# A change to a kernel

A Trainium2 kernel in raw Bass. Each change is traced through the code before it is run; then its result is given, and at the end why.

## The inputs

From the reference program:

~~~python
D_MODEL = 1024
BATCH = 1
SEQ = 512
DEPTH = 1
DA_HEADS = 8
DA_DH = 64
DA_QK = DA_HEADS * 2 * DA_DH
DA_V = DA_HEADS * 2 * DA_DH
DA_QBLOCK = 128
ROPE_THETA = 10000.0
GDN_HEADS = 8
GDN_DK = 128
GDN_DV = 128
GDN_QK = GDN_HEADS * GDN_DK
GDN_VW = GDN_HEADS * GDN_DV
GDN_CONV_DIM = 2 * GDN_QK + GDN_VW
CONV_K = 5
GDN_CHUNK = 64
N_EXPERTS = 16
EXPERT_FF = 2048
CAP_FACTOR = 2
NORM_EPS = 1e-6
IN_WIDTH = 2 * DA_QK + DA_V + GDN_CONV_DIM + GDN_VW + 4 * GDN_HEADS + 2 * D_MODEL
CHUNK = 64
BAND_PREV = 8
BAND = (BAND_PREV + 1) * CHUNK
REL_CLIP = 256
N_REL = REL_CLIP + CHUNK
W_A = D_MODEL // 2
HEAD_A = 64
H_A = W_A // HEAD_A
W_B = D_MODEL // 2
HEAD_B = 64
H_B = W_B // HEAD_B
DECAY_LORA = 64
A_LORA = 64
GATE_LORA = 128
D_FF = 4 * D_MODEL
ATT_COLS = 3 * W_A
RWKV_COLS = 3 * W_B + DECAY_LORA + A_LORA + GATE_LORA
GATE_COLS = 2 * D_MODEL
IN_COLS = ATT_COLS + RWKV_COLS + GATE_COLS
RMS_EPS = 1e-6
GN_EPS = HEAD_B * 1e-5
NEG_INF = -1e30
def setup_inputs(seed=0):
    out = dict(first_inputs(seed))
    for name, value in second_inputs(seed + 1).items():
        if name != "x":
            out[name + "_2"] = value
    return out
def setup_inputs(seed=0):
    import zlib
    import numpy as np
    out = dict(_drawn_inputs(seed))
    spreads = {}
    factors = {'gdn_norm_w': 3.597,
     'lambda_q1': 3.628,
     'lambda_k1': 8.0,
     'subln_w': 2.994,
     'norm2_w': 2.814,
     'lambda_k2': 2.856}
    for name, (base, spread) in spreads.items():
        noise = np.random.default_rng([zlib.crc32(name.encode()), seed]).standard_normal(out[name].shape)
        drawn = base * np.exp(spread * noise) if base else spread * noise
        out[name] = __import__('jax').numpy.asarray(drawn.astype(out[name].dtype))
    for name, factor in factors.items():
        out[name] = (out[name] * factor).astype(out[name].dtype)
    return out
~~~

## The kernel

This version passes the check below. Parts that the changes do not touch are left out, as marked.

~~~python
import math
from contextlib import ExitStack
import numpy as np
import concourse.bass as bass
from concourse import mybir
F32 = mybir.dt.float32
F32R = mybir.dt.float32r
ALU = mybir.AluOpType
ACT = mybir.ActivationFunctionType
AX = mybir.AxisListType
P = 128
T = 512
# ... lines 13 to 18 left out
HG = 4
# ... lines 20 to 39 left out
HALF = 16
# ... lines 41 to 99 left out
CHAINS = (
# ... lines 101 to 130 left out
    "gd_gram 16, r_proj 14",
# ... lines 132 to 154 left out
    "at_exp 64, iv_c32_1 16, mo_tanh 32, pn1_ln 1",
    "at_pt 32, iv_c16_1 2, mo_y 32, pn1_r 1",
    "an_sq 4, iv_rows1 16, mo_selt 16, pn1_sq 4",
# ... lines 158 to 164 stand in the diff
    "gn_r 2, t_sq 4",
    "gn_back 16, t_ln 4",
    "gd_eg 4, t_rn 4",
# ... lines 168 to 183 left out
    "lam_diff 2, iv_diag1 12, b_o 8",
    "ab_copied 1, iv_lt1 2, r_pads 1",
    "ab_t 2, iv_zero1 4, r_halves 5",
# ... lines 187 to 193 stand in the diff
    "at_max 32, gd_rows1 32, ro_aff 1",
    "at_negmax 32, gd_erows1 32, ro_round 9",
    "at_rcp 32, ro_top 8",
    "at_coef 32, ro_mask 4",
    "at_pd 32, ro_slot 1",
    "at_o 8, ro_pos 2",
# ... lines 200 to 206 stand in the diff
    "gn_scaled 16, mo_s 32",
# ... lines 208 to 214 stand in the diff
    "sc_kdv1 6, t_hats 8",
    "sc_state0 6, u_masked 32",
    "sc_state1 6, s_state 6",
# ... lines 218 to 249 left out
M_DYN = M_HI + 2 * SLOT
M_END = M_DYN + 29696
def build_program(nc, a):
    ctx = ExitStack()
    with ctx:
        sbuf_at = (nc.sbuf_base + 127) // 128 * 128
        S = nc.alloc_sbuf_tensor_at("S", [P, M_END], F32, offset=sbuf_at)
        PS = ctx.enter_context(nc.psum_tensor("PS", [P, 8, 512], F32))
        sems = {}
        def sem(name):
            first = CHAIN_OF.get(name, (name, 0))[0]
            if first not in sems:
                sems[first] = ctx.enter_context(nc.semaphore(first))
            return sems[first]
        def count(name, value):
            return sem(name), value + CHAIN_OF.get(name, (name, 0))[1]
        def at(off, *shape):
            n = 1
            for s in shape:
                n *= s
            v = S[:, off:off + n]
            if len(shape) == 2:
                v = v.rearrange("p (a b) -> p a b", a=shape[0])
            elif len(shape) == 3:
                v = v.rearrange("p (a b c) -> p a b c", a=shape[0], b=shape[1])
            return v
# ... lines 276 to 297 left out
        def grid(v, k):
            return v.rearrange("p (a b) -> p a b", a=k)
# ... lines 300 to 303 left out
        eps = small(1)
# ... lines 305 to 312 left out
        half_conv = small(24 * 5)
# ... lines 314 to 327 left out
        rnorm = small(8, TC)
        rnorm_l = small(8, TC)
# ... lines 330 to 348 left out
        for gr in range(2):
# ... lines 350 to 384 left out
        def split_act(act, name):
# ... lines 386 to 392 left out
            act.activation(r32(WH[k % 2]), slot_of(name), ACT.Copy).then_inc(sem("w_high"), 1)
# ... lines 394 to 405 left out
        def norm_act(act, tag, ready, weight):
# ... lines 407 to 415 left out
            act.activation(lnv, ss, ACT.Ln, bias=eps, scale=1.0 / D).then_inc(sem(tag + "_ln"), 1)
            act.wait_ge(*count(tag + "_ln", 1))
            act.activation(rs, lnv, ACT.Exp, scale=-0.5).then_inc(sem(tag + "_r"), 1)
            for dc in range(DC):
                act.wait_ge(*count(tag + "_tp", dc + 1))
                out = HT[:, dc, :] if tag == "n2" else r32(HT[:, dc, :])
                act.activation(out, PS[:, dc % 2, :], ACT.Copy, scale=vec(weight, dc)).then_inc(sem(tag + "_ht"), 1)
# ... lines 423 to 486 left out
        A_SCALE = 64 ** -0.5
# ... lines 488 to 582 left out
        def attention_act(act):
            for p in range(16):
# ... lines 585 to 590 left out
                act.activation(qk_raw[:, p % 2, :], PS[:, p % 2, :], ACT.Copy).then_inc(sem("qk_raw"), 1)
# ... lines 592 to 600 left out
            act.activation(lam_e, lam_e, ACT.Exp).then_inc(sem("lam_exp"), 1)
            act.wait_ge(*count("ab_abs", 1))
            act.activation(nexp_a, row("a_log"), ACT.Exp).then_inc(sem("ab_exp"), 1)
            act.activation(tmp16b, tmp16, ACT.Exp, scale=-1.0).then_inc(sem("ab_exp"), 1)
            act.wait_ge(*count("ab_exp", 2))
            act.activation(tmp16b, tmp16b, ACT.Ln, bias=1.0).then_inc(sem("ab_ln"), 1)
            act.activation(BETA, ab[:, :, 16:32], ACT.Tanh, scale=0.5).then_inc(sem("ab_ln"), 1)
            act.wait_ge(*count("ab_gc", 1))
            act.activation(NEG_EG, GC, ACT.Exp).then_inc(sem("ab_decays"), 1)
            act.activation(GL, GLAST, ACT.Exp).then_inc(sem("ab_decays"), 1)
            act.wait_ge(*count("ab_kd", 2))
            act.activation(KD, KD, ACT.Exp).then_inc(sem("ab_decays"), 1)
            def exps(i):
# ... lines 614 to 616 left out
                for t in range(2):
                    act.activation(pr[:, i % 2, t, :], PS[:, 2 * (i % 2) + t, :], ACT.Exp,
                                   bias=nmx[:, i % 4, t:t + 1], scale=A_SCALE,
                                   accum_out=sums[:, i, t:t + 1]).then_inc(sem("at_exp"), 1)
            def copy_turned(i):
# ... lines 622 to 624 left out
                act.activation(pT[:, i % 2, :], PS[:, 4 + i % 2, :], ACT.Copy).then_inc(sem("at_pt"), 1)
            for s in range(A_STEPS + 2):
                if s < A_STEPS:
                    exps(s)
                if s == 1:
                    act.wait_ge(*count("ab_turned", 1))
                    act.activation(GCT[0:64, :], PS[0:64, 4, 192:320], ACT.Copy).then_inc(sem("ab_rows"), 1)
# ... lines 632 to 637 left out
            act.activation(oln, oss, ACT.Ln, bias=eps, scale=1.0 / P).then_inc(sem("an_ln"), 1)
            act.wait_ge(*count("an_ln", 1))
            act.activation(ors, oln, ACT.Exp, scale=-0.5).then_inc(sem("an_r"), 1)
            act.wait_ge(*count("prepared", 4))
            for h in range(AH):
                act.wait_ge(*count("an_turned", h + 1))
                act.activation(OT[:, h, :], PS[:, h % 2, :], ACT.Copy, scale=sub_scaled).then_inc(sem("an_ot"), 1)
        def prepare_dve(dve):
            dve.memset(eps, EPS).then_inc(sem("eps_set"), 1)
            dve.wait_ge(*count("small_in", 48))
            dve.tensor_scalar(half_conv, vec("conv", 0, 120), 0.5, None, ALU.mult).then_inc(sem("prepared"), 1)
# ... lines 649 to 654 left out
        def attention_dve(dve):
# ... lines 656 to 675 left out
            dve.tensor_copy(ab, grid(PS[:, 4, 0:128], TC)).then_inc(sem("ab_copied"), 1)
# ... lines 677 to 689 left out
            dve.tensor_copy(GC[:, 0, :, :], cum[:, 0, :, 0:8]).then_inc(sem("ab_gcc"), 1)
            dve.tensor_copy(GC[:, 1, :, :], cum[:, 1, :, 8:16]).then_inc(sem("ab_gcc"), 1)
            dve.wait_ge(*count("ab_gcc", 2))
# ... lines 693 to 719 left out
            def output(h):
                dve.wait_ge(*count("at_pv", TC * (h + 1)))
                dve.tensor_tensor(OA[:, :, h * P:(h + 1) * P], grid(PS[:, 6 + h % 2, :], TC),
# ... lines 723 to 737 left out
            for tc in range(TC):
                o = grid(OA[:, tc, :], AH)
                dve.tensor_tensor(o, o, spread(ors[:, tc, :], P), ALU.mult).then_inc(sem("an_scaled"), 1)
        RAW = at(M_DYN, 12, T)
        TOK = at(M_DYN + 6144, 12, T)
        XTD = [at(M_DYN + 12288 + 2048 * d, HG, T) for d in range(2)]
        QKD = [at(M_DYN + 16384 + 2048 * d, HG, T) for d in range(2)]
        G0 = M_DYN + 20480
        OG = at(M_X, GH, T)
        SC = [dict(S=at(G0 + 2048 * d, T), R=at(G0 + 2048 * d + 512, T), VN=at(G0 + 2048 * d + 1024, T),
# ... lines 748 to 754 stand in the diff
            return bass.AP(gct_dram.tensor, (8 * d + HG * gr) * TC * P, [[0, P], [1, HG * TC * P]])
        def decayed(d):
            return (TOK[:, 0:HG, :], RAW[:, 8:12, :])[d]
# ... lines 758 to 761 left out
        def flat(t):
            return t.rearrange("p u s -> p (u s)")
        def blocks(t):
# ... lines 765 to 772 stand in the diff
                         4 * d, d == 0) for d in range(2)]
        SELECT = XTD[1]
        def select_rows(t):
            return t.rearrange("p u i -> p (u i)").rearrange("p (r m) -> p r m", r=HALF)
        def write_select(pool, t):
            return pool.tensor_copy(select_rows(t).rearrange("p r (b j) -> p r b j", b=8),
                                    ident.rearrange("p (b r) -> p r b", r=HALF).unsqueeze(3)
                                    .to_broadcast([P, HALF, 8, HALF]))
# ... lines 781 to 788 left out
        def inv_rows_pe(pe, w, n, sel, p):
            l, b = w["l"], w["bank"] + p % 2
# ... lines 791 to 795 left out
            for i, r in enumerate(steps_of(w)[2 * p:2 * p + 2]):
                mm = pe.matmul(PS[:, b, 256 * i:256 * i + 256], sel[:, r, :], w["C16"].rearrange("p u s -> p (u s)"),
# ... lines 798 to 802 left out
        def inv_u4_pe(pe, w, n):
            l, b = w["l"], w["bank"]
            pe.wait_ge(*count(f"iv_lt{l}", n + 1))
            pe.wait_ge(*count(f"iv_wide{l}", 3 * (n + 1)))
            for u in range(16):
                mm = pe.matmul(PS[:, b, 32 * u:32 * u + 32], blocks(w["LT"])[:, u, :], w["X16"][:, u, :], start=True, stop=True)
            mm.then_inc(sem(f"iv_mm{l}"), 1)
        def inv_x4_pe(pe, w, n):
            l, b = w["l"], w["bank"]
            s = slice(HALF, 2 * HALF) if w["forward"] else slice(0, HALF)
            pe.wait_ge(*count(f"iv_low{l}", 5 * n + 1))
            for k in range(4):
                q = quadrant(k)
                for u in range(16):
                    mm = pe.matmul(PS[q, b + k, HALF * u:HALF * u + HALF], w["U4"][q, u, :], w["XT32"][q, u, s],
                                   start=True, stop=True)
                mm.then_inc(sem(f"iv_mm{l}"), 1)
        def inv_u5_pe(pe, w, n):
            l, b = w["l"], w["bank"]
            pe.wait_ge(*count(f"iv_asm{l}", 10 * n + 5))
            for i, (src, dst) in enumerate(pairs_of(w)):
                for u in range(16):
                    mm = pe.matmul(PS[dst, b + i, 32 * u:32 * u + 32], units(w["PT"])[src, u // TC, u % TC, dst], w["X32"][src, u, :],
                                   start=True, stop=True)
            mm.then_inc(sem(f"iv_mm{l}"), 1)
        def inv_x5_pe(pe, w, n):
            l, b = w["l"], w["bank"]
            for i, (src, dst) in enumerate(pairs_of(w)):
                pe.wait_ge(*count(f"iv_low{l}", 5 * n + 2 + i))
                for u in range(16):
                    mm = pe.matmul(PS[src, b + 2 + i, 32 * u:32 * u + 32], w["U5"][dst, u, :], w["XT32"][dst, u, :],
                                   start=True, stop=True)
                mm.then_inc(sem(f"iv_mm{l}"), 1)
        def inv_u6_pe(pe, w, n):
            l, b = w["l"], w["bank"]
# ... lines 838 to 845 left out
        def inv_x6_pe(pe, w, n):
            l, b = w["l"], w["bank"]
# ... lines 848 to 856 left out
        def inv_corners_act(act, w, n):
            par = const("par")
            for k in range(4):
# ... lines 860 to 866 stand in the diff
            l = w["l"]
            act.wait_ge(*count(f"iv_mm{l}", 12 * n + 1))
            act.activation(w["U4"], grid(PS[:, w["bank"], :], 16), ACT.Copy).then_inc(sem(f"iv_low{l}"), 1)
        def inv_u5_act(act, w, n):
            l = w["l"]
            act.wait_ge(*count(f"iv_mm{l}", 12 * n + 6))
            for i, (src, dst) in enumerate(pairs_of(w)):
                act.activation(w["U5"][dst, :, :], grid(PS[dst, w["bank"] + i, :], 16), ACT.Copy).then_inc(sem(f"iv_low{l}"), 1)
        def inv_diag_act(act, w, n):
# ... lines 876 to 878 left out
            for i in range(2):
                q = quadrant(i if w["forward"] else 2 + i)
                act.activation(w["X64"][q, :, 32 * i:32 * i + 32], w["X32"][q, :, :], ACT.Copy).then_inc(sem(f"iv_diag{l}"), 1)
            for k in range(4):
                act.activation(blocks(w["XT"])[quadrant(k), :, quadrant(k)], w["XT32"][quadrant(k), :, :], ACT.Copy)\
                    .then_inc(sem(f"iv_diag{l}"), 1)
        def inv_u6_act(act, w, n):
            l, far = w["l"], far_half(w)
            for i in range(2):
                act.wait_ge(*count(f"iv_mm{l}", 12 * n + 9 + i))
                act.activation(w["U6"][far, 8 * i:8 * i + 8, :], grid(PS[far, w["bank"] + i, :], 8), ACT.Copy)\
                    .then_inc(sem(f"iv_low{l}"), 1)
        def inv_start_dve(dve, w, n):
            dve.tensor_copy(w["W"], every(const("eye16"), 16)).then_inc(sem(f"iv_step{w['l']}"), 1)
# ... lines 893 to 899 stand in the diff
            s = slice(r + 1, HALF) if w["forward"] else slice(0, r)
            m = s.stop - s.start
            if i % 2 == 0:
                dve.wait_ge(*count(f"iv_rows{l}", 8 * n + i // 2 + 1))
            dve.wait_ge(*count(f"iv_step{l}", 31 * n + 2 * i + 1))
            rows = grid(PS[:, w["bank"] + (i // 2) % 2, 256 * (i % 2):256 * (i % 2) + 256], 16)
            tmp = grid(w["tmp"][:, 0:16 * m], 16)
            dve.tensor_tensor(tmp, rows[:, :, s], w["W"][:, :, r:r + 1].to_broadcast([P, 16, m]), ALU.mult)\
                .then_inc(sem(f"iv_step{l}"), 1)
            dve.wait_ge(*count(f"iv_step{l}", 31 * n + 2 * i + 2))
            dve.tensor_tensor(w["W"][:, :, s], w["W"][:, :, s], tmp, ALU.subtract).then_inc(sem(f"iv_step{l}"), 1)
        def inv_wide_dve(dve, w, n):
            l = w["l"]
            dve.wait_ge(*count(f"iv_step{l}", 31 * (n + 1)))
            for i in range(2):
                dve.tensor_tensor(w["XT32"][:, :, HALF * i:HALF * i + HALF], w["W"],
                                  const("par")[:, i:i + 1].unsqueeze(2).to_broadcast([P, 16, HALF]), ALU.mult)\
                    .then_inc(sem(f"iv_wide{l}"), 1)
            dve.wait_ge(*count(f"iv_wide{l}", 3 * n + 2))
            dve.transpose(flat(w["X16"]), flat(w["XT32"])).then_inc(sem(f"iv_wide{l}"), 1)
        def inv_x4_dve(dve, w, n):
            l, b = w["l"], w["bank"]
            s = slice(HALF, 2 * HALF) if w["forward"] else slice(0, HALF)
            for k in range(4):
                q = quadrant(k)
                dve.wait_ge(*count(f"iv_mm{l}", 12 * n + 2 + k))
                dve.tensor_tensor(w["XT32"][q, :, s], w["XT32"][q, :, s], grid(PS[q, b + k, 0:256], 16), ALU.subtract)\
                    .then_inc(sem(f"iv_asm{l}"), 1)
            dve.wait_ge(*count(f"iv_asm{l}", 10 * n + 4))
            dve.transpose(flat(w["X32"]), flat(w["XT32"])).then_inc(sem(f"iv_asm{l}"), 1)
        def inv_x5_dve(dve, w, n):
            l, b = w["l"], w["bank"]
            for i, (src, dst) in enumerate(pairs_of(w)):
                dve.wait_ge(*count(f"iv_zero{l}", 2 * n + 2))
                dve.wait_ge(*count(f"iv_mm{l}", 12 * n + 7 + i))
                dve.tensor_scalar(blocks(w["XT"])[src, :, dst], grid(PS[src, b + 2 + i, :], 16), -1.0, None, ALU.mult)\
# ... lines 936 to 940 left out
        def inv_x6_dve(dve, w, n):
            l, b = w["l"], w["bank"]
            near, far = near_half(w), far_half(w)
            for i in range(2):
                dve.wait_ge(*count(f"iv_mm{l}", 12 * n + 11 + i))
                dve.tensor_scalar(blocks(w["XT"])[near, 8 * i:8 * i + 8, far], grid(PS[near, b + 2 + i, :], 8), -1.0, None,
# ... lines 947 to 957 left out
        def group_pe(pe, gr):
            def to_tokens(gi):
                pe.wait_ge(*count("gc_silu", gi + 1))
                if gi >= 2:
                    pe.wait_ge(*count("gt_copied", gi - 1))
                for c in range(TC):
                    mm = pe.transpose(PS[:, 2 + gi % 2, block_of(c)], RAW[:, gi % 12, block_of(c)], ident)
                mm.then_inc(sem("gt_turned"), 1)
            for j in range(12):
                gi = 12 * gr + j
                if j % 2 == 0:
                    if gr and j == 0:
# ... lines 970 to 976 stand in the diff
                    to_tokens(gi - 2)
            to_tokens(12 * gr + 10)
            to_tokens(12 * gr + 11)
# ... lines 980 to 986 left out
        def group_act(act, gr):
            if gr == 0:
                split_act(act, ("g", 0, 0))
            for j in range(12 + 2):
                gi = 12 * gr + j
                if j < 12:
                    if j % 2 == 0:
                        split_act(act, after(("g", gr, j // 2)))
# ... lines 995 to 1004 stand in the diff
                if j >= 2:
                    act.wait_ge(*count("gt_turned", gi - 1))
                    act.activation(TOK[:, j - 2, :], PS[:, 2 + (gi - 2) % 2, :], ACT.Copy).then_inc(sem("gt_copied"), 1)
                if j >= 6:
                    d, hl = divmod(j - 6, HG)
                    act.wait_ge(*count("gd_neg", 2 * gr + d + 1))
                    for c in range(TC):
# ... lines 1012 to 1021 stand in the diff
        def group_dve(dve, gr):
            def sum_squares(j):
# ... lines 1024 to 1055 stand in the diff
            split_pool(pool, ("g", gr, 0))
            split_pool(pool, ("g", gr, 1))
            for j in range(8):
                n = 8 * gr + j
# ... lines 1060 to 1062 left out
                if n >= 2:
                    pool.wait_ge(*count("gn_ss", n - 1))
                pool.tensor_tensor(SQ[:, j % 2, :], TOK[:, j, :], TOK[:, j, :], ALU.mult).then_inc(sem("gn_sq"), 1)
                if j in (1, 2):
                    d = j - 1
                    pool.wait_ge(*count(f"gd_rows{d}", 16 * (gr + 1)))
                    t = blocks(DE[d])
                    pool.tensor_tensor(t, t, every(const("neg_b" if d else "neg_f"), 16), ALU.add).then_inc(sem("gd_neg"), 1)
            write_select(pool, SELECT).then_inc(sem("iv_sel"), 1)
        def heads_pe(pe, gr):
            pe.wait_ge(*count("gn_back", 8 * (gr + 1)))
            for b, o in ((0, HG), (HG, 0)):
                for hl in range(HG):
                    for c in range(TC):
                        mm = pe.matmul(PS[:, b + hl, block_of(c)], RAW[:, HG + hl, block_of(c)], RAW[:, o + hl, block_of(c)],
                                       start=True, stop=True)
                    mm.then_inc(sem("gd_gram"), 1)
            f, b = LANES
# ... lines 1081 to 1087 stand in the diff
                if p >= 2:
                    inv_rows_pe(pe, b, gr, sel, p - 2)
            inv_u4_pe(pe, f, gr)
            inv_rows_pe(pe, b, gr, sel, 7)
# ... lines 1092 to 1097 left out
            inv_x5_pe(pe, b, gr)
            inv_u6_pe(pe, f, gr)
            inv_u6_pe(pe, b, gr)
            inv_x6_pe(pe, f, gr)
# ... lines 1102 to 1107 stand in the diff
            for d in range(2):
                act.wait_ge(*count(f"gd_erows{d}", 16 * (gr + 1)))
                act.activation(decayed(d), decayed(d), ACT.Exp).then_inc(sem("gd_eg"), 1)
# ... lines 1111 to 1118 left out
        def heads_dve(dve, gr):
# ... lines 1120 to 1122 left out
            inv_start_dve(dve, b, gr)
            for d in range(2):
                for hl in range(HG):
# ... lines 1126 to 1135 stand in the diff
                    inv_small_dve(dve, b, gr)
                if i == 16:
                    inv_wide_dve(dve, f, gr)
# ... lines 1139 to 1149 left out
        def heads_pool(pool, gr):
            f, b = LANES
            for d in range(2):
                for hl in range(HG):
                    pool.wait_ge(*count("gd_pt", 8 * gr + HG * d + hl + 1))
# ... lines 1155 to 1172 stand in the diff
            return s if d == 0 else TC - 1 - s
        def heads_col(t, d, c, gr):
            return spread(t[:, d, c, HG * gr:HG * gr + HG], P)
        def beta_col(t, d, c, gr):
            return spread(t[:, c, 8 * d + HG * gr:8 * d + HG * gr + HG], P)
        def scan_pe(pe, gr):
# ... lines 1179 to 1185 stand in the diff
                        continue
                    c = block_of(chunk_of(d, s))
                    pe.wait_ge(*count(f"sc_state{d}", 3 * gr + s))
                    for h in range(HG):
                        mm = pe.matmul(PS[:, 4 * d, block_of(h)], RAW[:, HG + h, c], SC[d]["S"][:, block_of(h)],
# ... lines 1191 to 1202 left out
                for d in range(2):
# ... lines 1204 to 1207 left out
                    if k > 2:
                        pe.wait_ge(*count(f"sc_second{d}", 2 * gr + max(s - 2, 0)))
                    for h in range(HG):
                        o = PS[:, 4 * d + 2, block_of(h)]
                        mm = pe.matmul(o, SC[d]["VN"][:, block_of(h)], QKD[d][:, h, c], start=True, stop=(s == 0))
# ... lines 1213 to 1222 left out
        def scan_act(act, gr):
            split_act(act, ("g", 1, 0) if gr == 0 else ("z", 0))
            for s in range(2):
                for d in range(2):
                    act.wait_ge(*count(f"sc_o{d}", TC * gr + s + 1))
                    act.activation(OG[:, HG * gr:HG * gr + HG, block_of(chunk_of(d, s))],
                                   grid(PS[:, 4 * d + 2, :], HG), ACT.Copy).then_inc(sem(f"sc_first{d}"), 1)
        def scan_dve(dve, gr):
            for s in range(TC):
                for d in range(2):
# ... lines 1233 to 1236 left out
                    dve.tensor_tensor(grid(q["R"], HG), grid(PS[:, 4 * d, :], HG), heads_col(NEG_EG, d, c, gr), ALU.mult)\
                        .then_inc(sem(f"sc_t{d}"), 1)
                    dve.wait_ge(*count(f"sc_t{d}", 3 * gr + s))
                    dve.tensor_tensor(grid(q["R"], HG), grid(q["R"], HG), TOK[:, 8:12, block_of(c)], ALU.add)\
# ... lines 1241 to 1250 left out
                for d in range(2):
# ... lines 1252 to 1255 left out
                    if s == 0:
                        dve.tensor_copy(q["S"], PS[:, 4 * d + 3, :]).then_inc(sem(f"sc_state{d}"), 1)
                        continue
                    dve.tensor_tensor(grid(q["S"], HG), grid(q["S"], HG), beta_col(GL, d, c, gr), ALU.mult)\
                        .then_inc(sem(f"sc_faded{d}"), 1)
                    dve.wait_ge(*count(f"sc_faded{d}", 2 * gr + s))
                    dve.tensor_tensor(q["S"], q["S"], PS[:, 4 * d + 3, :], ALU.add).then_inc(sem(f"sc_state{d}"), 1)
                for d in range(2):
# ... lines 1264 to 1269 left out
                    dve.tensor_tensor(o, o, grid(PS[:, 4 * d + 2, :], HG), ALU.add).then_inc(sem(f"sc_second{d}"), 1)
# ... lines 1271 to 1275 left out
        def gate_pe(pe):
# ... lines 1277 to 1281 left out
            for d in range(2):
                pe.wait_ge(*count(f"sc_second{d}", 4))
                pe.wait_ge(*count(f"sc_state{d}", 6))
# ... lines 1285 to 1296 left out
        def gate_act(act):
            for d in range(2):
                act.wait_ge(*count(f"sc_second{d}", 4))
            for h in range(GH):
# ... lines 1301 to 1311 left out
                act.activation(ZR[:, h % 2, :], ZL[:, h % 2, :], ACT.Exp, scale=-0.5).then_inc(sem("zn_r"), 1)
            for h in range(GH):
# ... lines 1314 to 1318 left out
                act.activation(ZT[:, h % 2, :], PS[:, h % 2, :], ACT.Tanh, scale=0.5).then_inc(sem("z_tanh"), 1)
# ... lines 1320 to 1427 left out
        def GDN_DVE(dve):
            dve.wait_ge(*count("ot_out", 16))
            dve.memset(PB, 0.0).then_inc(sem("pads"), 1)
# ... lines 1431 to 1554 left out
        def router_act(act):
            norm_act(act, "n2", [("x1_done", 8)], "norm2")
            act.wait_ge(*count("ro_shift", 1))
            act.activation(AFF, LOG, ACT.Exp).then_inc(sem("ro_exp"), 1)
        def router_dve(dve):
# ... lines 1560 to 1571 left out
            for tc in range(TC):
                dve.tensor_copy(ACCX[:, tc, :], X[:, tc, :]).then_inc(sem("mo_start"), 1)
# ... lines 1574 to 1592 left out
            dve.tensor_copy(POS.rearrange("p e t -> p t e"), grid(PS[:, 3, 0:TC * NE], TC)).then_inc(sem("ro_pos"), 1)
# ... lines 1594 to 1596 left out
            dve.wait_ge(*count("mo_start", TC))
# ... lines 1598 to 1683 left out
        def experts_act(act):
            def take(i):
                for dc in range(DC):
                    act.wait_ge(*count("mo_gathered", i * 2 + (dc // 4 + 1)))
                    act.activation(XE[:, dc, :], PS[:, dc // 4, (dc % 4) * P:(dc % 4 + 1) * P], ACT.Copy,
                                   scale=vec("norm2", dc)).then_inc(sem("mo_x"), 1)
            def body(i):
                for e in range(2):
                    for g in range(2):
# ... lines 1693 to 1696 left out
                        act.activation(ETH, PS[:, 2 + g, :], ACT.Tanh, scale=0.5).then_inc(sem("mo_tanh"), 1)
# ... lines 1698 to 1709 left out
                    for half in range(2):
                        c = half if e == 0 else 1 - half
                        act.activation(YE[c * CAP:(c + 1) * CAP, 512 * half:512 * half + 512],
                                       PS[c * CAP:(c + 1) * CAP, 6 + half, :], ACT.Copy).then_inc(sem("mo_y"), 1)
                    if e == 0:
                        act.wait_ge(*count("mo_turned", i + 1))
                        act.activation(SELT, PS[:, 0, :], ACT.Copy).then_inc(sem("mo_selt"), 1)
                        act.activation(SELT2, PS[:, 1, :], ACT.Copy).then_inc(sem("mo_selt"), 1)
# ... lines 1718 to 1772 left out
        def final1_act(act):
# ... lines 1774 to 1778 left out
            act.activation(lnv, ss, ACT.Ln, bias=eps, scale=1.0 / D).then_inc(sem("f1_ln"), 1)
            act.wait_ge(*count("f1_ln", 1))
            act.activation(rs, lnv, ACT.Exp, scale=-0.5).then_inc(sem("f1_r"), 1)
# ... lines 1782 to 1827 left out
        def split2_act(act, name):
# ... lines 1829 to 1833 left out
            act.activation(r32(WH[k % 2]), slot2(name), ACT.Copy).then_inc(sem("w2_high"), 1)
# ... lines 1835 to 1940 left out
        def band_act(act):
            for p in range(8):
# ... lines 1943 to 1946 left out
                act.activation(dst, PS[:, p % 2, :], ACT.Copy).then_inc(sem("b_qk_done"), 1)
            for j in range(2):
                split2_act(act, after2(("v", j)))
            for tc in range(TC):
                act.wait_ge(*count("b_v", TC + tc + 1))
                act.activation(V2[:, tc, :], PS[:, 4 + tc, :], ACT.Copy).then_inc(sem("b_v_done"), 1)
            for s in range(UNITS2 + 2):
# ... lines 1954 to 1959 left out
                if s >= 2:
# ... lines 1961 to 1965 left out
                    act.activation(PT2[:, i % 2, 0:n], PS[:, 2 + i % 2, 0:n], ACT.Copy).then_inc(sem("b_pt"), 1)
            act.wait_ge(*count("x2_kept", 16))
            for m in range(4):
                act.wait_ge(*count("b_ya_turned", m + 1))
                act.activation(YAT[:, m, :], PS[:, m % 2, :], ACT.Copy).then_inc(sem("b_yat"), 1)
# ... lines 1971 to 2034 left out
        def shift_act(act):
            for t in range(14):
# ... lines 2037 to 2042 left out
                act.activation(PADR[:, t % 2, 1:1 + T], PS[:, t % 2, :], ACT.Copy).then_inc(sem("r_copied"), 1)
            act.wait_ge(*count("r_shift", 14))
            act.activation(FR[0:64, 12, :], FR[0:64, 12, :], ACT.Tanh).then_inc(sem("r_lora"), 1)
            act.activation(SIG, SIG, ACT.Tanh, scale=0.5).then_inc(sem("r_lora"), 1)
# ... lines 2047 to 2094 left out
        def tiles_act(act):
            for m in range(4):
# ... lines 2097 to 2101 left out
                act.activation(TM[:, 2, :], TM[:, 2, :], ACT.Ln, scale=2.0 ** 30).then_inc(sem("t_ln"), 1)
                act.wait_ge(*count("t_ln", m + 1))
                act.activation(TM[:, 2, :], TM[:, 2, :], ACT.Exp, scale=-0.5, bias=s_c30).then_inc(sem("t_rn"), 1)
                act.wait_ge(*count("t_cs", 2 * (m + 1)))
                if m:
                    act.wait_ge(*count("t_hats", 2 * m))
                    act.wait_ge(*count("t_ar", 2 * m))
                act.activation(TM[:, 3, :], TM[:, 0, :], ACT.Exp).then_inc(sem("t_exps"), 1)
                act.activation(TM[:, 5, :], TM[:, 0, :], ACT.Exp, scale=-1.0).then_inc(sem("t_exps"), 1)
                act.activation(TM[:, 4, :], TM[:, 4, :], ACT.Exp).then_inc(sem("t_exps"), 1)
# ... lines 2112 to 2116 left out
            act.activation(e_mid, cmid, ACT.Exp).then_inc(sem("t_ends_exp"), 1)
            act.activation(e_end, cend, ACT.Exp).then_inc(sem("t_ends_exp"), 1)
            act.activation(e_rest, e_rest, ACT.Exp).then_inc(sem("t_ends_exp"), 1)
        def tiles_dve(dve):
            dve.wait_ge(*count("r_sig", 9))
            for m in range(4):
# ... lines 2123 to 2127 left out
                dve.tensor_tensor_scan(C, const("reset"), LW[:, m, :], 0.0, ALU.mult, ALU.add).then_inc(sem("t_cum"), 1)
                if m:
                    dve.wait_ge(*count("t_ar", 2 * m))
# ... lines 2131 to 2135 left out
                dve.wait_ge(*count("t_cum", m + 1))
# ... lines 2137 to 2154 left out
                dve.tensor_tensor(AR[m][:, :, 0, :], grid(TM[:, 1, :], TC), grid(TM[:, 4, :], TC), ALU.mult)\
                    .then_inc(sem("t_ar"), 1)
                dve.tensor_tensor(AR[m][:, :, 1, :], grid(r, TC), grid(TM[:, 3, :], TC), ALU.mult)\
                    .then_inc(sem("t_ar"), 1)
# ... lines 2159 to 2163 left out
            dve.tensor_copy(bon, grid(PS[:, 5, 0:TC * H2], TC)).then_inc(sem("t_bon"), 1)
# ... lines 2165 to 2217 left out
        def units_dve(dve, m):
# ... lines 2219 to 2223 left out
            for tc in range(TC):
                for d in range(2):
                    n = 8 * m + 2 * tc + d
                    dve.wait_ge(*count("u_scores", n + 1))
                    dve.tensor_tensor(SCO[2 * (m % 2) + d][:, :, block_of(tc)], grid(PS[:, d, :], 4),
                                      grid(const("mask4"), 4), ALU.mult).then_inc(sem("u_masked"), 1)
# ... lines 2230 to 2279 left out
        def state_act(act, hf):
            for c in range(TC):
                k = TC * hf + c
                act.wait_ge(*count("s_rhs", k + 1))
                act.activation(grid(SP_.rearrange("p a b -> p (a b)"), 2), PS[:, 0:2, 0:P], ACT.Copy).then_inc(sem("s_rhs_copied"), 1)
# ... lines 2285 to 2287 left out
                act.activation(SA_, PS[:, 4, 0:256], ACT.Copy, scale=-1.0).then_inc(sem("s_sa_copied"), 1)
# ... lines 2289 to 2334 left out
        def rout_act(act):
# ... lines 2336 to 2338 left out
            act.activation(gl_, gv, ACT.Ln, bias=s_gneps, scale=1.0 / 64).then_inc(sem("g_ln"), 1)
            act.wait_ge(*count("g_ln", 1))
            act.activation(gv, gl_, ACT.Exp, scale=-0.5).then_inc(sem("g_ln"), 1)
            for m in range(4):
                act.wait_ge(*count("g_turned", m + 1))
                act.activation(YBT[:, m, :], PS[:, m % 2, :], ACT.Copy).then_inc(sem("g_ybt"), 1)
# ... lines 2345 to 2411 left out
        def merge2_act(act):
            for k in range(4):
                for m in (2, 3):
                    split2_act(act, ("m", k, m))
                for m in (2, 3):
                    if m == 3 and k == 3:
                        split2_act(act, ("o", 0))
                    for j in range(2):
# ... lines 2420 to 2423 left out
                        act.activation(MG_T[:, 2 * (m - 2) + j, :], PS[:, 2 * m + j, :], ACT.Tanh, scale=0.5,
                                       bias=s_gbh[:, g:g + 1]).then_inc(sem("m2_tanh"), 1)
# ... lines 2426 to 2457 left out
        def post_norm_act(act, tag, ready, U):
# ... lines 2459 to 2465 left out
            act.activation(lnv, ss, ACT.Ln, bias=eps, scale=1.0 / D).then_inc(sem(tag + "_ln"), 1)
            act.wait_ge(*count(tag + "_ln", 1))
            act.activation(rs, lnv, ACT.Exp, scale=-0.5).then_inc(sem(tag + "_r"), 1)
# ... lines 2469 to 2538 left out
        def ffn_dve(dve):
# ... lines 2540 to 2554 left out
            for n in range(8):
                u = UD[n // 2][:, 512 * (n % 2):512 * (n % 2) + 512]
                dve.tensor_tensor(u, u, PS[:, n, :], ALU.add).then_inc(sem("dn_copied"), 1)
# ... lines 2558 to 2653 left out
        def _(sp):
# ... lines 2655 to 2663 left out
            for n, (src, done, value) in enumerate(loads):
# ... lines 2665 to 2679 left out
                if n == where[("g", 0, 2)]:
                    for d in range(2):
                        sp.dma_start(DE[d].rearrange("p u i -> p (u i)"), decay_rows(0, d)).then_inc(sem(f"gd_rows{d}"), 16)
                if n in (where[("g", 1, 0)], where[("z", 0)]):
# ... lines 2684 to 2686 left out
                    for d in range(2):
                        sp.dma_start(decayed(d).rearrange("p u i -> p (u i)"), decay_rows(gr, d)).then_inc(sem(f"gd_erows{d}"), 16)
# ... lines 2689 to 2691 left out
                if n == where[("g", 1, 2)]:
                    for d in range(2):
                        sp.dma_start(DE[d].rearrange("p u i -> p (u i)"), decay_rows(1, d)).then_inc(sem(f"gd_rows{d}"), 16)
# ... lines 2695 to 2778 left out
~~~

## The check

Each version is built for the chip and then run in the instruction-level simulator with its race detector on. The run must end, and the outputs must be finite and agree with the reference within bounds. A version can fail by a data race, a semaphore race, a deadlock, NaN or inf, wrong values, a read of memory that it has not written, or a refusal by the build. The simulator fills memory that was never written with NaN and refuses most reads of bytes that still belong to an earlier tile.

## Change 1, to the kernel above

~~~diff
--- before.py
+++ after.py
@@ -158,7 +158,7 @@
     "an_ln 1, iv_step1 62, b_yat 4",
     "an_r 1, iv_wide1 6, r_copied 14",
     "an_ot 8, f1_sq 4, up_relu 32",
-    "gp_copied 24, f1_ln 1, dn_copied 8",
+    "gp_copied 48, f1_ln 1, dn_copied 8",
     "gc_tanh 24, f1_r 1, pn2_sq 4",
     "gt_copied 24, r_lora 2",
     "gn_ln 2, r_gates 8",
@@ -187,7 +187,7 @@
     "ab_abs 1, iv_pt1 8, r_diff 14",
     "ab_sp 2, iv_sel 2, r_shift 14",
     "ab_g 1, gd_neg 4, r_sig 9",
-    "ab_gcc 2, gd_qdec 4, t_cum 4",
+    "ab_gcc 2, gd_qdec 8, t_cum 4",
     "ab_gc 1, gd_rows0 32, t_kk 4",
     "ab_kd 2, gd_erows0 32, t_kp 8",
     "ab_done 2, t_ends 12",
@@ -200,7 +200,7 @@
     "an_ss 4, t_cs 8",
     "an_scaled 4, t_bonus 4",
     "pads 1, t_max 4",
-    "gc_tap 120, mo_start 4",
+    "gc_tap 96, mo_start 4",
     "gc_silu 24, mo_pair 16",
     "gn_ss 16, mo_sel 56",
     "gn_q 2, t_norm 4",
@@ -208,7 +208,7 @@
     "mo_h 32",
     "mo_acc 64",
     "gd_pt 16, x2_done 4",
-    "gd_qk 16, t_ar 8",
+    "gd_qk 8, t_ar 8",
     "sc_vn0 8, g_cent 1",
     "sc_kdv0 6, t_b 4",
     "sc_vn1 8, g_var 1",
@@ -748,7 +748,7 @@
                    KDV=at(G0 + 2048 * d + 1536, T)) for d in range(2)]
         DE = [at(G0 + 3072 + 2048 * d, HG, T) for d in range(2)]
         PB = at(G0 + 7168, 2, T + 4)
-        ACC = at(G0, 2, T)
+        ACC = PS[:, 6:8, :]
         TH = at(G0 + 1024, 2, T)
         SQ = at(G0 + 2048, 2, T)
         def decay_rows(gr, d):
@@ -765,8 +765,8 @@
             return t.rearrange("p u (c i) -> p (u c) i", c=TC)
         def lane_of(l, PT, XT, base, W, big, bank, forward):
             return dict(l=l, PT=PT, XT=XT, bank=bank, forward=forward,
-                        C32=at(base, 16, 32), X16=at(base, 16, 32), X32=at(base, 16, 32),
-                        C16=at(base + 512, 16, HALF), tmp=at(base + 768, 256), U4=at(base + 512, 16, 32), U5=at(base + 512, 16, 32),
+                        X16=at(base, 16, 32), X32=at(base, 16, 32), C32=(at(base, 16, HALF), grid(PS[:, bank + 3, 0:256], 16)),
+                        C16=at(base + 512, 16, HALF), tmp=PS[:, bank + 2, 0:256], U4=at(base + 512, 16, 32), U5=at(base + 512, 16, 32),
                         XT32=at(base + 1024, 16, 32), W=at(W, 16, HALF), LT=at(big, HG, T),
                         X64=at(big, 16, 64), U6=at(big + 1024, 16, 64))
         LANES = [lane_of(d, at(M_HI + 2048 * d, HG, T), XTD[d], G0 + 1536 * d, G0 + 8200 + 256 * d, G0 + 3072 + 2048 * d,
@@ -860,7 +860,7 @@
                 q = quadrant(k)
                 for i in range(2):
                     s = slice(32 * k + HALF * i, 32 * k + HALF * i + HALF)
-                    act.activation(w["C32"][q, :, HALF * i:HALF * i + HALF].rearrange("p (u c) s -> p u c s", u=HG),
+                    act.activation(w["C32"][i][q].rearrange("p (u c) s -> p u c s", u=HG),
                                    units(w["PT"])[q, :, :, s], ACT.Copy, scale=par[q, i:i + 1])\
                         .then_inc(sem(f"iv_c32_{w['l']}"), 1)
         def inv_u4_act(act, w, n):
@@ -893,7 +893,7 @@
         def inv_small_dve(dve, w, n):
             l = w["l"]
             dve.wait_ge(*count(f"iv_c32_{l}", 8 * (n + 1)))
-            dve.tensor_tensor(w["C16"], w["C32"][:, :, 0:HALF], w["C32"][:, :, HALF:2 * HALF], ALU.add)\
+            dve.tensor_tensor(w["C16"], w["C32"][0], w["C32"][1], ALU.add)\
                 .then_inc(sem(f"iv_c16_{l}"), 1)
         def inv_step_dve(dve, w, n, i):
             l, r = w["l"], steps_of(w)[i]
@@ -970,7 +970,7 @@
                         pe.wait_ge(*count("low_back", 32))
                     await_split(pe, ("g", gr, j // 2))
                 if gi >= 2:
-                    pe.wait_ge(*count("gp_copied", gi - 1))
+                    pe.wait_ge(*count("gp_copied", 2 * (gi - 1)))
                 split_tile(pe, PS[:, gi % 2, :], parts_of(("g", gr, j // 2)), P * (j % 2), HTL)\
                     .then_inc(sem("gp_proj"), 1)
                 if j >= 2:
@@ -995,10 +995,24 @@
                     act.wait_ge(*count("gp_proj", gi + 1))
                     act.wait_ge(*count("pads", 1))
                     if gi >= 2:
-                        act.wait_ge(*count("gc_tap", 5 * (gi - 1)))
+                        act.wait_ge(*count("gc_tap", 4 * (gi - 1)))
                     act.activation(PB[:, gi % 2, 2:2 + T], PS[:, gi % 2, :], ACT.Copy).then_inc(sem("gp_copied"), 1)
+                    tile = 8 * (j // 4) + HG * gr + j % 4
+                    if gi >= 2:
+                        act.wait_ge(*count("gc_silu", gi - 1))
+                    if gr and j == 0:
+                        for d in range(2):
+                            act.wait_ge(*count(f"sc_second{d}", 2))
+                            act.wait_ge(*count(f"sc_state{d}", 3))
+                    act.activation(ACC[:, gi % 2, :], PS[:, gi % 2, :], ACT.Copy, scale=half_conv[:, 5 * tile + 2:5 * tile + 3])\
+                        .then_inc(sem("gp_copied"), 1)
+                if j == 12:
+                    act.wait_ge(*count("gn_ss", 8 * (gr + 1)))
+                    act.activation(rnorm_l, rnorm, ACT.Ln, bias=eps).then_inc(sem("gn_ln"), 1)
+                    act.wait_ge(*count("gn_ln", gr + 1))
+                    act.activation(rnorm, rnorm_l, ACT.Exp, scale=-0.5).then_inc(sem("gn_r"), 1)
                 if 1 <= j <= 12:
-                    act.wait_ge(*count("gc_tap", 5 * gi))
+                    act.wait_ge(*count("gc_tap", 4 * gi))
                     if gi >= 3:
                         act.wait_ge(*count("gc_silu", gi - 2))
                     act.activation(TH[:, (gi - 1) % 2, :], ACC[:, (gi - 1) % 2, :], ACT.Tanh).then_inc(sem("gc_tanh"), 1)
@@ -1012,10 +1026,6 @@
                         e = DE[d][:, hl, block_of(c)]
                         mm = act.activation(e, e, ACT.Exp, bias=NGC[:, d, c, HG * gr + hl:HG * gr + hl + 1])
                     mm.then_inc(sem("gd_decay"), 1)
-            act.wait_ge(*count("gn_ss", 8 * (gr + 1)))
-            act.activation(rnorm_l, rnorm, ACT.Ln, bias=eps).then_inc(sem("gn_ln"), 1)
-            act.wait_ge(*count("gn_ln", gr + 1))
-            act.activation(rnorm, rnorm_l, ACT.Exp, scale=-0.5).then_inc(sem("gn_r"), 1)
             for j in range(8):
                 act.wait_ge(*count("gn_turned", 8 * gr + j + 1))
                 act.activation(RAW[:, j, :], PS[:, 4 + j % 2, :], ACT.Copy).then_inc(sem("gn_back"), 1)
@@ -1024,32 +1034,33 @@
                 n = 8 * gr + j
                 dve.wait_ge(*count("gn_sq", n + 1))
                 dve.tensor_reduce(rnorm[:, j, :], grid(SQ[:, j % 2, :], TC), AX.X, ALU.add).then_inc(sem("gn_ss"), 1)
-            for j in range(13):
+            def silu(j):
+                n = 12 * gr + j
+                dve.wait_ge(*count("gc_tanh", n + 1))
+                dve.scalar_tensor_tensor(RAW[:, j, :], TH[:, n % 2, :], 1.0, ACC[:, n % 2, :], ALU.add, ALU.mult)\
+                    .then_inc(sem("gc_silu"), 1)
+            for j in range(12):
                 gi = 12 * gr + j
-                if j < 12:
-                    tile = 8 * (j // 4) + HG * gr + j % 4
-                    dve.wait_ge(*count("gp_copied", gi + 1))
-                    if gi >= 2:
-                        dve.wait_ge(*count("gc_silu", gi - 1))
-                    acc, pb = ACC[:, gi % 2, :], PB[:, gi % 2, :]
-                    for tap in range(5):
-                        w = half_conv[:, 5 * tile + tap:5 * tile + tap + 1]
-                        if tap == 0:
-                            dve.tensor_scalar(acc, pb[:, 0:T], w, None, ALU.mult).then_inc(sem("gc_tap"), 1)
-                        else:
-                            dve.wait_ge(*count("gc_tap", 5 * gi + tap))
-                            dve.scalar_tensor_tensor(acc, pb[:, tap:tap + T], w, acc, ALU.mult, ALU.add)\
-                                .then_inc(sem("gc_tap"), 1)
+                tile = 8 * (j // 4) + HG * gr + j % 4
+                if j == 11:
+                    sum_squares(7)
+                dve.wait_ge(*count("gp_copied", 2 * (gi + 1)))
+                for n, tap in enumerate((0, 1, 3, 4)):
+                    w = half_conv[:, 5 * tile + tap:5 * tile + tap + 1]
+                    if n:
+                        dve.wait_ge(*count("gc_tap", 4 * gi + n))
+                    dve.scalar_tensor_tensor(ACC[:, gi % 2, :], PB[:, gi % 2, tap:tap + T], w, ACC[:, gi % 2, :],
+                                             ALU.mult, ALU.add).then_inc(sem("gc_tap"), 1)
                 if j >= 1:
-                    dve.wait_ge(*count("gc_tanh", gi))
-                    dve.scalar_tensor_tensor(RAW[:, j - 1, :], TH[:, (gi - 1) % 2, :], 1.0, ACC[:, (gi - 1) % 2, :],
-                                             ALU.add, ALU.mult).then_inc(sem("gc_silu"), 1)
-                if 4 <= j < 12:
+                    silu(j - 1)
+                if 4 <= j < 11:
                     sum_squares(j - 4)
             dve.wait_ge(*count("gn_r", gr + 1))
             dve.tensor_scalar(rnorm[:, 0:4, :], rnorm[:, 0:4, :], P ** -0.5, None, ALU.mult).then_inc(sem("gn_q"), 1)
             dve.wait_ge(*count("gn_q", gr + 1))
             for j in range(8):
+                if j == 3:
+                    silu(11)
                 t = grid(TOK[:, j, :], TC)
                 dve.tensor_tensor(t, t, spread(rnorm[:, j, :], P), ALU.mult).then_inc(sem("gn_scaled"), 1)
         def group_pool(pool, gr):
@@ -1081,7 +1092,7 @@
             sel = select_rows(SELECT)
             pe.wait_ge(*count("iv_sel", gr + 1))
             pe.wait_ge(*count("gd_pt", 8 * (gr + 1)))
-            pe.wait_ge(*count("gd_qk", 8 * (gr + 1)))
+            pe.wait_ge(*count("gd_qk", HG * (gr + 1)))
             for p in range(7 + 2):
                 if p < 8:
                     inv_rows_pe(pe, f, gr, sel, p)
@@ -1102,6 +1113,10 @@
             inv_x6_pe(pe, b, gr)
         def heads_act(act, gr):
             f, b = LANES
+            for hl in range(HG):
+                act.wait_ge(*count("gd_gram", 8 * gr + HG + hl + 1))
+                act.activation(QKD[0][:, hl, :], PS[:, HG + hl, :], ACT.Copy).then_inc(sem("gd_qk"), 1)
+            act.wait_ge(*count("gd_pt", 8 * (gr + 1)))
             for w in (f, b):
                 act.wait_ge(*count(f"iv_pt{w['l']}", HG * (gr + 1)))
                 inv_corners_act(act, w, gr)
@@ -1126,10 +1141,6 @@
                     dve.wait_ge(*count("gd_decay", 8 * gr + HG * d + hl + 1))
                     dve.wait_ge(*count("gd_gram", 8 * gr + hl + 1))
                     dve.tensor_tensor(LANES[d]["PT"][:, hl, :], PS[:, hl, :], DE[d][:, hl, :], ALU.mult).then_inc(sem("gd_pt"), 1)
-            for d in range(2):
-                for hl in range(HG):
-                    dve.wait_ge(*count("gd_gram", 8 * gr + HG + hl + 1))
-                    dve.tensor_tensor(QKD[d][:, hl, :], PS[:, HG + hl, :], DE[d][:, hl, :], ALU.mult).then_inc(sem("gd_qk"), 1)
             inv_small_dve(dve, f, gr)
             for i in range(15 + 5):
                 if i == 5:
@@ -1155,18 +1166,21 @@
                     t, h = grid(LANES[d]["PT"][:, hl, :], TC), HG * gr + hl
                     pool.tensor_tensor(t, t, BETA[:, :, 8 * d + h:8 * d + h + 1].to_broadcast([P, TC, P]), ALU.mult)\
                         .then_inc(sem(f"iv_pt{d}"), 1)
+            pool.wait_ge(*count("gd_qk", HG * (gr + 1)))
+            for n, d in enumerate((1, 0)):
+                pool.tensor_tensor(QKD[d], QKD[0], DE[d], ALU.mult).then_inc(sem("gd_qdec"), 1)
+            pool.wait_ge(*count("gd_qdec", 4 * gr + 2))
             for w in (f, b):
                 pool.wait_ge(*count(f"iv_pt{w['l']}", HG * (gr + 1)))
-                pool.wait_ge(*count("gd_qk", 8 * gr + HG * (w["l"] + 1)))
                 inv_lt_pool(pool, w, gr)
             inv_clear_pool(pool, f, gr)
-            for d in range(2):
-                pool.wait_ge(*count("gd_eg", 2 * gr + d + 1))
-                pool.tensor_tensor(decayed(d), RAW[:, 0:HG, :], decayed(d), ALU.mult).then_inc(sem("gd_qdec"), 1)
             pool.wait_ge(*count("iv_step1", 31 * (gr + 1)))
             inv_clear_pool(pool, b, gr)
             inv_zero_pool(pool, f, gr)
             inv_zero_pool(pool, b, gr)
+            for d in range(2):
+                pool.wait_ge(*count("gd_eg", 2 * gr + d + 1))
+                pool.tensor_tensor(decayed(d), RAW[:, 0:HG, :], decayed(d), ALU.mult).then_inc(sem("gd_qdec"), 1)
         def qdec(d, hl):
             return TOK[:, hl, :] if d == 0 else RAW[:, 8 + hl, :]
         def chunk_of(d, s):
@@ -1179,7 +1193,7 @@
             for l in range(2):
                 pe.wait_ge(*count(f"iv_asm{l}", 10 * (gr + 1)))
                 pe.wait_ge(*count(f"iv_diag{l}", 6 * (gr + 1)))
-            pe.wait_ge(*count("gd_qdec", 2 * (gr + 1)))
+            pe.wait_ge(*count("gd_qdec", 4 * (gr + 1)))
             for s in range(TC):
                 for d in range(2):
                     if s == 0:
~~~

### Trace

1. Inventory, in diff order.
- CHAINS: gp_copied 24→48, gd_qdec 4→8, gc_tap 120→96, gd_qk 16→8.
- `ACC` moves from G0 to PSUM banks 6 and 7.
- `C32` becomes a pair: 256 floats at `base`, 256 in bank+3. `tmp` moves to bank+2.
- `inv_corners_act` and `inv_small_dve` index the pair.
- group_pe: gp_copied wait doubled. group_act: a second copy per tile (centre tap) and new waits; the rnorm Ln/Exp moves to j == 12.
- group_dve: four taps, silu as a function, sum_squares(7) at j == 11, silu(11) inside the scaling loop.
- heads: ACT copies banks 4–7 to QKD[0]; Pool multiplies by DE; gd_qk and gd_qdec waits change; the decayed products move to the end of Pool's list.
- scan_pe: gd_qdec wait 4*(gr+1).

2. Counts. gp_copied: 24 tiles × 2 = 48. gc_tap: 24 × 4 = 96. gd_qk: 2 groups × HG 4 = 8. gd_qdec: 2 × (2 + 2) = 8. Each matches its table entry, so the chained successors f1_ln, t_cum, mo_start and t_ar get the right offsets. gd_qk is now raised by ACT and t_ar by DVE. Could they mix? scan_pe of group 1 waits gd_qdec 8, which Pool reaches only after its own gd_qk 8 wait, and DVE's tiles work lies beyond the whole first layer. No mixing.

3. Operand legality. The Trainium skill's PSUM page says a VectorE instruction given two PSUM tensor inputs reads the second as zeros. Tap: in0 PB (SBUF), in1 ACC (PSUM). silu: TH (SBUF), ACC (PSUM). inv_small: C32[0] SBUF, C32[1] PSUM. First step op: rows PSUM, W SBUF, output PSUM. Second: W SBUF, tmp PSUM. One each. Pool's new multiplies touch QKD and DE, both `at(...)`, so GpSimd stays off PSUM. PSUM writes are fp32. tmp needs at most 16 × 15 = 240 of 256 columns. C32[i][q] is [32,16,16], and splits to p u c s with u = 4.

4. Conv, first trips. gi=0: ACT waits gp_proj 1 and pads 1, writes PB[0], then bank 6 with scale column 5*tile+2; gp_copied = 2. DVE waits 2, runs taps 0,1,3,4 with waits gc_tap 1,2,3. ACT at gi=1 writes PB[1] and bank 7, waits gc_tap 4, and runs tanh on bank 6 while DVE may start tile 1 in bank 7. DVE silu(0) waits gc_tanh 1. At gi=2, ACT waits gc_tap 4 for PB[0] and gc_silu 1 before rewriting bank 6. PE at gi=2 waits gp_copied 2, both reads of bank 0. At any time ACT and DVE hold different ACC banks: tanh(gi-1) reads bank (gi-1)%2; DVE, past those taps, does silu(gi-2) and taps gi in the other, and taps gi+1 need an ACT copy issued later.
The highest tile is 16+4+3 = 23, column 117 of 120. half_conv was written before `prepared` 4, which attention_act awaited.

5. Who held banks 6 and 7 before? For group 0, DVE's `output(h)` read them; the pads memset follows on DVE, and ACT waits pads 1. For group 1, scan 0 used bank 6 for o and bank 7 for the state of d=1. ACT waits sc_second 2 and sc_state 3 at j == 0; second is raised at s=2,3 and state three times per group (`3 * gr + s`), so both are final values for group 0. PE's scan writes precede gp_proj 13 in PE order. ACT's sc_first reads are earlier in ACT's FIFO. In the group phase the printed PE lines use banks 0–3, and gn_back reads 4 and 5. No conflict.

6. Deadlock at the tail of the conv? DVE j=11 begins with sum_squares(7), which needs gn_sq from TOK[7]. ACT copies TOK[7] in its j=9, after PE turned tile 7 (silu(7), DVE j=8) and after tanh(8) (taps of tile 8, DVE j=8). Nothing there needs DVE j=11. ACT j=11 needs gc_silu 10, which is silu(9) at DVE j=10. ACT j=12 waits gn_ss 8, raised at DVE j=11, then raises gn_r, then tanh(11) on gc_tap 48. DVE waits gn_r, scales three tiles, then silu(11) finds tanh(11) coming without further need. ACT j=13 waits gt_turned 12, which needs silu(11); DVE does not wait on that. PE's to_tokens(11) precedes its gn turns, and DVE's scaling does not wait on PE. The chain runs out.
In group 1 the same with +12: gi=12 waits gc_silu 11 and gc_tap 44, already met.

7. silu(11) reads bank 7 late; may heads_pe overwrite it? heads_pe waits gn_back 8(gr+1), which needs the last gn_scaled, issued on DVE after silu(11). TH[1] at G0+1536 is reused by lane 1's C32, also after that. Safe.

8. heads, banks 4–7. Grams: the first four counts fill banks 0–3, the next four 4–7; ACT waits 8*gr+4+hl+1 and copies bank 4+hl. PE waits gd_qk 4(gr+1) before its inverse rows use bank 4 or 5. inv_corners then writes bank 3 (lane f) and bank 7 (lane b). DVE's last read of bank 3 is gd_pt, awaited by the new ACT wait 8(gr+1). Bank 7's earlier read is ACT's own, and ACT is strict FIFO. Does anything read corners too soon? DVE waits iv_c32 8(n+1): four quadrants × two. PE's inv_x4 enters banks b+2 and b+3 only after iv_low, after inv_u4's iv_wide wait, which DVE raises after all 31 steps. tmp and C32 are dead by then. tmp in bank 2: DVE was the only reader of that gram, and its first step waits for iv_rows0, which PE raises only after its gd_pt 8(gr+1) wait. Bank 6: lane b steps follow iv_c32_1, after ACT's copies.

9. QKD products. Pool: QKD[1] = QKD[0]*DE[1], then QKD[0] = QKD[0]*DE[0]; the order (1, 0) keeps the raw copy for the first. Do the Q7 cores break this? The Trainium skill's GPSIMD page warns only of partitions another core wrote; here each core reads and writes its own. LT[d] shares DE[d]'s address, G0+3072+2048d: Pool waits gd_qdec 4*gr+2 before inv_lt_pool, and DVE's DE reads ended at gd_pt 8, which Pool already awaited in its iv_pt loop. ACT's later X64 and U6 writes there depend on iv_lt. DE was last written by ACT before gd_decay, ahead of gd_pt. For group 1, ACT's overwrite of QKD[0] waits a gram that PE issues after scan 0.

10. Moved decayed products. Pool now waits iv_step1 31 and the zeroing before gd_eg. Does PE need qdec earlier? Only scan_pe waits it, at 4(gr+1), after the inverse. ACT's gd_eg does not depend on Pool's tail in the printed lines. The waits in inv_zero_pool and those before the erows DMA are left out; the diff changes neither. QKD's old gd_qk cover for PE's scan passes to gd_qdec, whose count includes both QKD products.

11. Values. Centre tap by ACT, four added by DVE: the same five-tap sum times 0.5. The corners sum and the row steps are unchanged algebra. The QK product is the same per direction, with DE decayed and masked as before.

12. Weighing. No fault appears in counts, banks, operands or order. The riskiest new access is ACT's write to ACC in banks 6 and 7 at the start of group 1, closed by `act.wait_ge(*count(f"sc_second{d}", 2))` and the sc_state wait. Residual doubt lies in left-out waits and detector strictness over same-engine reuse. The forecast is a pass.

Verdict before the run: it passes the check (chance of passing: 86 in 100).

### Result

The version failed with a data race.

~~~text
RaceCondition: Single-core race (core 0)
WRITE(PS) without proper synchronization with prior op READ(PS) which is Activation instruction #269, but this WRITE is only synchronized with Activation instructions through #265.
Prior Instruction I-10937 : ACT Activation wait:S[gd_gram]>=8 out=[dt.float32@S_49_set+40160:[[51936, 128], [1, 512]]] in=[dt.float32@PS_set+3584:[[4096, 128], [1, 512]], 0, 1, 0] func=ActivationFunctionType.Copy  update:S[gd_qk]++1
Current Instruction I-10950 : ACT Activation out=[dt.float32@PS_set+3584:[[4096, 32], [1, 256]]] in=[dt.float32@S_49_set+20208:[[51936, 32], [128, 16], [1, 16]], 0, dt.float32@S_49_set+1937:[[51936, 32], [1, 1]], 0] func=ActivationFunctionType.Copy  update:S[at_exp]++1
~~~

## Trying a fix

The prior instruction, I-10937 (Activation #269), is the fourth new copy in `heads_act`: offset 3584 is 7 * 512, bank 7, and its `gd_gram` wait is for 8. I-10950 is lane 1's first corner write with i=1 into the new `C32` half, `bank + 3` = 7; its semaphore `at_exp` heads the chain that holds `iv_c32_1`. ACT waits on `gd_pt` and `iv_pt1`, but never on `gd_qk`, so it is synchronized only through #265. Issue order, on which step 8 relied, does not count as completion. A `gd_qk` wait for HG * (gr + 1) before the corners covers all four copies, and through `iv_c32_1` DVE's `tmp` in bank 6. Pool repeats the slip: its second product overwrites `QKD[0]` while its first may still read it. A `gd_qdec` wait belongs between them.

~~~diff
--- before.py
+++ after.py
@@ -1118,4 +1118,5 @@
                 act.activation(QKD[0][:, hl, :], PS[:, HG + hl, :], ACT.Copy).then_inc(sem("gd_qk"), 1)
             act.wait_ge(*count("gd_pt", 8 * (gr + 1)))
+            act.wait_ge(*count("gd_qk", HG * (gr + 1)))
             for w in (f, b):
                 act.wait_ge(*count(f"iv_pt{w['l']}", HG * (gr + 1)))
@@ -1169,4 +1170,6 @@
             pool.wait_ge(*count("gd_qk", HG * (gr + 1)))
             for n, d in enumerate((1, 0)):
+                if n:
+                    pool.wait_ge(*count("gd_qdec", 4 * gr + 1))
                 pool.tensor_tensor(QKD[d], QKD[0], DE[d], ALU.mult).then_inc(sem("gd_qdec"), 1)
             pool.wait_ge(*count("gd_qdec", 4 * gr + 2))
~~~

ACT reaches the corners with all four bank reads complete, and Pool rewrites `QKD[0]` only after the raw copy has been read. Both waits ask for increments that the same engine has already issued, 4 or 8 on `gd_qk` and 1 or 5 on `gd_qdec`, so neither can deadlock and no total changes. The remaining risk is a later race that this one hid, most likely around the moved decayed products or a left-out DMA wait. Chance of passing: 85 in 100.

The patched version passed the check.

The run confirms the `gd_qk` wait as the cure for the reported pair; the patched version was not run on a chip. The Pool wait was not tested alone, and no message named that pair. The cause's claim that the second product overwrites `QKD[0]` while the first "may still read it" is not established: all operands start at the same partition, so each core takes its own share in turn. On a chip, that wait likely adds more order than needed.

## Why change 1 failed

The deciding rule comes from the message: an ACT write such as this one needs a proven completion of ACT's own prior read of the same bytes. Neither wait in front of the corners supplied it: `gd_pt` is raised by DVE, and Pool raises `iv_pt` before its new `gd_qk` wait.

Before the change DVE made the QK reads of banks 4–7 and `C32` lay in SBUF, so no corner write met them.

Whether a chip would be harmed is unclear. The Trainium skill's PSUM page calls ScalarE's queue strict FIFO, while its VectorE page measures same-engine read-after-write as unsafe. Neither settles a write after a read on ACT.

The trace in hindsight. Step 8 reached the exact pair and closed it wrongly: "Bank 7's earlier read is ACT's own, and ACT is strict FIFO." Queue order was taken for completion, without asking which wait proves the copy finished. Step 12's "No fault appears in counts, banks, operands or order" rests on this and is false for order, as the check judges it.

The printed old code gave the warning. DVE itself raised `gc_silu` after reading ACC, yet waited `dve.wait_ge(*count("gc_silu", gi - 1))` before tap 0 overwrote that buffer: a same-engine write after read, guarded by a semaphore.

Step 5 used the same FIFO argument for the `sc_first` reads of bank 6. That reason is insufficient, though the patched version passes with those lines unchanged.

Step 9 asked whether Pool's second multiply could spoil `QKD[0]` for the first, and answered that each core reads and writes only its own partitions. The patched version puts a wait between the two, so its pass neither refutes that answer nor shows how the checker would judge the bare pair.

To carry over. When a change makes an engine overwrite bytes that the same engine has read, trace a semaphore wait, direct or through other engines, or an explicit drain of that engine, back to that read's completion; ScalarE's strict FIFO queue did not satisfy the race detector here.
